# A change to a kernel

A Trainium2 kernel in raw Bass. Each change is traced through the code before it is run; then its result is given, and at the end why.

## The inputs

From the reference program:

~~~python
D_MODEL = 2048
BATCH = 1
SEQ = 256
DEPTH = 1
D_MIX = D_MODEL
SB_HEAD_DIM = 64
SB_WIDTH = D_MIX // 4
SB_HEADS = SB_WIDTH // SB_HEAD_DIM
SSM_WIDTH = D_MIX // 4
SSM_GROUP_CH = 16
SSM_GROUPS = SSM_WIDTH // SSM_GROUP_CH
SSM_STATE = 64
DIFF_WIDTH = D_MIX - SB_WIDTH - SSM_WIDTH
DIFF_HEAD_DIM = 64
DIFF_V_DIM = 2 * DIFF_HEAD_DIM
DIFF_HEADS = DIFF_WIDTH // DIFF_V_DIM
IN_COLS = 3 * SB_WIDTH + SSM_WIDTH + 3 * DIFF_WIDTH
N_GROUPS = 4
EXPERTS_PER_GROUP = 8
N_EXPERTS = N_GROUPS * EXPERTS_PER_GROUP
TOP_K_IN_GROUP = 2
D_EXPERT = D_MODEL // 4
Q_BLOCK = 128
EPS = 1e-6
kernel_name = 'hybrid_sb_s5_diffattn_hmoe'
~~~

The reference program's inputs, by name, type and shape:

~~~text
x: float32 [1, 256, 2048]
norm_mix_g: float32 [1, 2048]
w_in: float32 [1, 2048, 5120]
sb_norm_g: float32 [1, 512]
ssm_lam_re: float32 [1, 32, 64]
ssm_lam_im: float32 [1, 32, 64]
ssm_b_re: float32 [1, 32, 64, 16]
ssm_b_im: float32 [1, 32, 64, 16]
ssm_c_re: float32 [1, 32, 16, 64]
ssm_c_im: float32 [1, 32, 16, 64]
ssm_d: float32 [1, 32, 16]
ssm_log_dt: float32 [1, 32]
ssm_w_glu: float32 [1, 512, 512]
ssm_b_glu: float32 [1, 512]
ssm_norm_g: float32 [1, 512]
diff_lq1: float32 [1, 64]
diff_lk1: float32 [1, 64]
diff_lq2: float32 [1, 64]
diff_lk2: float32 [1, 64]
diff_subln_g: float32 [1, 128]
w_out: float32 [1, 2048, 2048]
norm_ffn_g: float32 [1, 2048]
router_group_w: float32 [1, 2048, 4]
router_group_b: float32 [1, 4]
router_expert_w: float32 [1, 4, 2048, 8]
router_expert_b: float32 [1, 4, 8]
expert_w1: float32 [1, 32, 2048, 512]
expert_w3: float32 [1, 32, 2048, 512]
expert_w2: float32 [1, 32, 512, 2048]
final_norm_g: float32 [2048]
~~~

## The kernel

This version passes the check below. Parts that the changes do not touch are left out, as marked.

~~~python
import concourse.bass as bass
from concourse import mybir
from contextlib import ExitStack
import math
D = 2048
T = 256
P = 128
TB = T // P
DC = D // P
SBW = D // 4
SBH = SBW // 64
SSW = D // 4
# ... lines 13 to 16 left out
NG, EPG = 4, 8
NE = NG * EPG
# ... lines 19 to 26 left out
SLOTS_B = 6
SLOT = 32
IOTA = 64
QE = P // SLOT
QG = 8
HG = QG // QE
ITERS = NE // QE
GROUPS = NE // QG
BANKS, BANKS_0 = (0, 1, 5), (1, 5, 6)
EXTRA = 16
ITEMS = NE + EXTRA
# ... lines 38 to 45 left out
UNITS_A = 2 * NB + len(OUT_UNITS)
ROWS = 8 * UNITS_A
# ... lines 48 to 64 left out
def build(nc, x, norm_mix_g, w_in, sb_norm_g, lam_re, lam_im, b_re, b_im, c_re, c_im, ssm_d, log_dt,
          w_glu, b_glu, ssm_norm_g, lq1, lk1, lq2, lk2, subln_g, w_out, norm_ffn_g,
          rg_w, rg_b, re_w, re_b, e_w1, e_w3, e_w2, final_g, out):
    F = mybir.dt.float32
    BF = mybir.dt.bfloat16
    I32 = mybir.dt.int32
# ... lines 71 to 73 left out
    ds = bass.ds
    ctx = ExitStack()
    with ctx:
        def sb(name, shape, dt=F):
            return ctx.enter_context(nc.sbuf_tensor(name, shape, dt))
        def sem(name):
            return ctx.enter_context(nc.semaphore(name))
# ... lines 81 to 85 left out
        reg_t = sb("reg_t", [P, DC * T])
# ... lines 87 to 95 left out
        reg_s = sb("reg_s", [P, 4096])
# ... lines 97 to 99 left out
        y_hi_t = nc.alloc_sbuf_tensor_at("y_hi_t", [P, D], R, offset=reg_t_at)
        y_lo_t = nc.alloc_sbuf_tensor_at("y_lo_t", [P, D], R, offset=reg_t_at + 4 * 2048)
        h_hi = nc.alloc_sbuf_tensor_at("h_hi", [P, TB, DC, P], R, offset=reg_d_at)
        h_lo = nc.alloc_sbuf_tensor_at("h_lo", [P, TB, DC, P], R, offset=reg_d_at + 4 * 4096)
        selS = nc.alloc_sbuf_tensor_at("selS", [P, TB, QG, SLOT], R, offset=reg_s_at + 4 * 3136)
        ident_r = nc.alloc_sbuf_tensor_at("ident_r", [P, P], R, offset=reg_s_at + 4 * 3712)
        def slot(s):
# ... lines 107 to 114 stand in the diff
            return slot(s).rearrange("p (c n) -> p c n", n=D)
        def v3(ap, b):
            return ap.rearrange("p (a b) -> p a b", b=b)
# ... lines 118 to 196 left out
        ring_in = [sem(f"ring_in{i}") for i in range(SLOTS_B)]
        row_hi = sem("row_hi")
        row_lo = sem("row_lo")
# ... lines 200 to 206 stand in the diff
        c_in = sem("c_in")
# ... lines 208 to 284 left out
        rk_ready = sem("rk_ready")
# ... lines 286 to 294 stand in the diff
        e_gev = sem("e_gev")
        e_gs = sem("e_gs")
        e_gsev = sem("e_gsev")
        e_st = sem("e_st")
        e_stev = sem("e_stev")
        e_a1 = sem("e_a1")
        e_a3 = sem("e_a3")
        e_hT = sem("e_hT")
# ... lines 303 to 305 left out
        e_ylo = sem("e_ylo")
        e_comb = sem("e_comb")
# ... lines 308 to 317 left out
        lg = v3(reg_s[:, 2048:2048 + 2 * 36], 36)
        sel = v3(reg_s[:, 2128:2128 + 2 * NE], NE)
        selb = reg_s[:, 2256:2256 + NE].bitcast(BF).rearrange("p (b e) -> p b e", e=NE)
        x_p = v3(reg_s[:, 2288:2288 + 2 * NE], NE)
        rtmp = reg_s[:, 2352:2352 + 256]
# ... lines 323 to 329 stand in the diff
        x_d = reg_s[:, 2888:2920].rearrange("p (b r q) -> p b r q", b=2, r=2)
        x_m = reg_s[:, 3000:3032].rearrange("p (b r q) -> p b r q", b=2, r=2)
        x_w = reg_s[:, 2608:2640].rearrange("p (b r q) -> p b r q", b=2, r=2)
        ids = reg_s[:, 2688:2688 + ITEMS].bitcast(I32)
        c_int = reg_s[:, 2960:2960 + NE].bitcast(I32)
        x_id = reg_s[:, 2640:2640 + ITEMS]
        iota_q = reg_s[:, 3840:3840 + QG * SLOT]
        x_t = v3(reg_t[:, 2048:2048 + ITEMS * NE], NE)
        r_ = lambda o, w: v3(rtmp[:, o:o + 2 * w], w)
        r_gm, r_m1, r_m2, r_mx, r_gs, r_dn, r_w1, r_w2 = (r_(2 * i, 1) for i in range(8))
        r_tp, r_el, r_e1, r_e2, r_s8, r_g8, r_t8 = (r_(16 + 16 * i, EPG) for i in range(7))
        r_goh, r_xg, r_ex, r_desc = r_(128, NG), r_(136, 5), r_(146, 5), rtmp[:, 156:164]
        r_big = rtmp[:, 164:228].rearrange("p (b k e) -> p b k e", b=2, e=EPG)
        r_d1, r_d2, r_lt, r_dw = (r_(228 + 2 * i, 1) for i in range(4))
        q_ = lambda o: reg_s[:, o:o + 64].rearrange("p (b k e) -> p b k e", b=2, e=EPG)
        k_ = lambda o: reg_s[:, o:o + 8].rearrange("p (b k) -> p b k", b=2)
# ... lines 346 to 354 left out
        hs = reg_y[:, 3072:3072 + EC * SLOT]
        hT = v3(reg_y[:, 3328:3328 + EC * SLOT], SLOT)
        h_sq_t = reg_s[:, 0:2048].rearrange("p (k b n) -> p k b n", k=2, b=TB)
        def h_columns(b, k):
            return xt[:, b, 512 * k:512 * k + 512].rearrange("p (q c) -> p c q", c=DC)
        fg = slot(slot_of(0))[:, 0:D]
        junk = reg_y[:, 0:2048]
# ... lines 362 to 369 stand in the diff
        out_v = out.rearrange("o (b p) d -> p (o b) d", p=P)
# ... lines 371 to 374 left out
        def _(sp):
            for b in range(TB):
                sp.dma_start(xt[:, b, :], x_v[:, b, :]).then_inc(x_in[b], 16)
            sp.dma_start(spar[:, 0, :], lam_re.rearrange("l (j h) n -> (l j) (h n)", h=2)).then_inc(lam_in, 16)
            sp.dma_start(spar[:, 1, :], lam_im.rearrange("l (j h) n -> (l j) (h n)", h=2)).then_inc(lam_in, 16)
            sp.dma_start(dt2[:, :], log_dt.rearrange("l (j h) -> (l j) h", h=2)).then_inc(lam_in, 16)
            sp.dma_start(prow[:, 0, :], norm_mix_g.rearrange("l (c p) -> (l c) p", p=P)).then_inc(par_in, 16)
            sp.dma_start(prow[:, 1, :], norm_ffn_g.rearrange("l (c p) -> (l c) p", p=P)).then_inc(par_in, 16)
            for i, r in enumerate((sb_norm_g, ssm_norm_g, b_glu)):
                sp.dma_start(prow[4 * i:4 * i + 4, 2, :], r.rearrange("l (c p) -> (l c) p", p=P)).then_inc(par_in, 16)
            sp.dma_start(prow[12:16, 2, :], ssm_d.rearrange("l (q g) c -> (l q) (g c)", q=4)).then_inc(par_in, 16)
            sp.dma_start(prow[0:1, 3, :], subln_g).then_inc(par_in, 16)
            def later_parameters():
                for k, (cn, c) in enumerate(((cnat, c_re), (cnat2, c_im))):
                    cv = c.rearrange("l (q g) c n -> (l g c) q n", q=4)
                    for d in range(2):
                        sp.dma_start(cn[:, :, d, :], cv).then_inc(c_in, 16)
                for i, r in enumerate((lq1, lk1, lq2, lk2)):
                    sp.dma_start(lamv[:, i, :], r.broadcast_to([P, 64])).then_inc(lq_in, 16)
# ... lines 394 to 396 left out
                sp.dma_start(rw[:, :, 0:NG], rg_w.rearrange("l (c p) e -> p (l c) e", p=P)).then_inc(rw_in, 16)
                sp.dma_start(g_rows[:, :], norm_ffn_g.rearrange("l (p c) -> p (l c)", p=P)).then_inc(gr_in, 16)
                sp.dma_start(rbias[:, 0:NG], rg_b.broadcast_to([P, NG])).then_inc(rw_in, 16)
                sp.dma_start(rbias[:, NG:], re_b.rearrange("l g e -> l (g e)").broadcast_to([P, NE])).then_inc(rw_in, 16)
            for n in range(UNITS_A):
# ... lines 402 to 408 left out
                if n >= SLOTS_A:
                    if 8 * (n - SLOTS_A + 1) <= R0:
                        sp.wait_ge(row_used, 8 * (n - SLOTS_A + 1))
                    else:
                        sp.wait_ge(row_lo, 8 * (n - SLOTS_A + 1) - R0)
                dst = slot(s).rearrange("p (c n) -> p c n", n=src.shape[-1])
                if n == 0:
                    sp.dma_start(dst[:, 0:4, :], src[:, 0:4, :]).then_inc(w0_in, 16)
                    sp.dma_start(dst[:, 4:8, :], src[:, 4:8, :]).then_inc(ring_in[s], 16)
                else:
                    sp.dma_start(dst, src).then_inc(ring_in[s], 16)
                if n == 1:
                    later_parameters()
                if n == 12:
                    sp.wait_ge(sy_used, ST)
                    for b in range(TB):
                        sp.dma_start(xt[:, b, :], x_v[:, b, :]).then_inc(x2_in, 16)
# ... lines 426 to 432 stand in the diff
            item(0, 0)
# ... lines 434 to 440 stand in the diff
                sp.wait_ge(f_out, 4 * (1 - b) + c1)
                w = slice(512 * c0, 512 * c1)
                sp.dma_start(out_v[:, b, w], xt[:, b, w]).then_inc(f_st, 16)
            sp.wait_ge(f_st, 16 * len(parts))
        @block.gpsimd
        def _(g):
# ... lines 447 to 451 left out
            G = nc.gpsimd
# ... lines 453 to 473 left out
            G.tensor_copy(iota_s[:, :], iota_i).then_inc(cst, 1)
            G.memset(bnat[:, :, :, :], 0.0).then_inc(b_zero, 1)
# ... lines 476 to 482 left out
            G.memset(ph[:, 1, :, 0:1], 0.0).then_inc(k_zero, 1)
            row = [R0]
            def lows(done):
                while row[0] < min(done + BUFS, ROWS):
# ... lines 487 to 489 left out
                    G.tensor_tensor(w_lo[:, i % BUFS, :], unit(u % SLOTS_A)[:, c, :], w_hi[:, i % BUFS, :], ALU.subtract).then_inc(row_lo, 1)
                    row[0] += 1
                g.wait_ge(row_lo, row[0] - R0)
            def x_low(chunks):
                for c in chunks:
                    g.wait_ge(row_used, R0 - DC + X_ORDER.index(c) + 1)
                    G.tensor_tensor(act_lo[:, c, :], act_x[:, c, :], act_hi[:, c, :], ALU.subtract).then_inc(x_lo, 1)
# ... lines 497 to 500 left out
            lows(ROWS)
# ... lines 502 to 517 stand in the diff
            cp = ACT.Copy
            half = D // 2
# ... lines 520 to 524 left out
            A.activation(x_sqr[:, 1, 0:half], xt[:, 1, 0:half], ACT.Square, accum_out=rmsc[:, 14:15]).then_inc(xsum, 1)
# ... lines 526 to 532 left out
            def highs(done):
                while row[0] < min(done + BUFS, ROWS):
# ... lines 535 to 538 left out
                    if i - R0 >= BUFS:
                        a.wait_ge(row_used, i - BUFS + 1)
                    A.activation(w_hi[:, i % BUFS, :], unit(u % SLOTS_A)[:, c, :], cp).then_inc(row_hi, 1)
                    row[0] += 1
            def evac(n_):
                kind, i, _c = BLOCKS[n_]
                highs(16 * (n_ + 1))
                a.wait_ge(row_used, 16 * (n_ + 1))
# ... lines 547 to 562 left out
            a.wait_ge(tr_done, DC // 2)
# ... lines 564 to 580 left out
            a.wait_ge(tr_evac_v, DC)
# ... lines 582 to 660 left out
            def y_high(k):
                a.wait_ge(row_used, 16 * (NB - 1) + 4 * k + 4)
# ... lines 663 to 702 left out
            def h_evac(n_):
                a.wait_ge(tr_done, DC // 2 + n_ + 1)
# ... lines 705 to 733 left out
            def a_silu(n_):
                a.wait_ge(e_hT, n_ + 1)
# ... lines 736 to 780 stand in the diff
                a.wait_ge(f_rs, 3 - 2 * b)
                A.activation(rmsc[:, 4 + b:5 + b], rmsc[:, 2 + b:3 + b], ACT.Sqrt).then_inc(f_rt, 1)
        @block.vector
        def _(v):
# ... lines 785 to 806 left out
            half = D // 2
# ... lines 808 to 937 left out
            def s_pair(p):
# ... lines 939 to 965 left out
                V.tensor_tensor(flat[1], s_df[:, 0, 1, :], s_df[:, 1, 0, :], ALU.subtract).then_inc(s_state, 1)
# ... lines 967 to 1019 left out
            def df_diff(h):
# ... lines 1021 to 1029 left out
                V.scalar_tensor_tensor(df_a[:, P:3 * P], df_p1[0], ri[:, 2:3], df_t[:, P:3 * P],
                                       ALU.mult, ALU.subtract).then_inc(d_a, 1)
# ... lines 1032 to 1035 left out
            def y_low(k):
                v.wait_ge(y_hi, k + 1)
                w = slice(4 * k, 4 * k + 4)
                V.tensor_tensor(act_lo[:, w, :], yT[:, w, :], act_hi[:, w, :], ALU.subtract).then_inc(y_lo, 1)
# ... lines 1040 to 1051 left out
                df_diff(h)
            v.wait_ge(nrt, 4)
# ... lines 1054 to 1059 stand in the diff
                v.wait_ge(hp_hi, TB * (k + 1))
                for b in range(TB):
                    V.tensor_tensor(h_lo[:, b, :, 32 * k:32 * k + 32], h_columns(b, k), h_hi[:, b, :, 32 * k:32 * k + 32],
                                    ALU.subtract).then_inc(hp_lo, 1)
            v.wait_ge(x2_in, 16 * TB)
            for k in range(4):
                v.wait_ge(row_used, rows_out((5, 5, 6, 8)[k]))
# ... lines 1067 to 1071 left out
            v.wait_ge(tr_done, DC)
# ... lines 1073 to 1135 left out
            first = x_c.unsqueeze(1).broadcast_to([P, TB, NE])
# ... lines 1137 to 1140 left out
            def step(ins, g_, k):
                ins.then_inc(sel_step, 1)
                v.wait_ge(sel_step, g_ * 6 + k)
            def select_slots(g_, nq):
                w = nq * SLOT
                out = [selS[:, b, 0:nq, :].rearrange("p q s -> p (q s)") for b in range(TB)]
                for b in range(TB):
                    last = V.tensor_scalar(out[b], iota_q[:, 0:w], x_r[:, b, 0:1], None, ALU.is_equal)
                step(last, g_, 2)
                for b in range(TB):
                    last = V.scalar_tensor_tensor(out[b], iota_q[:, 0:w], x_r[:, b, 1:2], out[b], ALU.is_equal, ALU.add)
                last.then_inc(e_sel, 1)
            def select_weights(g_, nq):
                o4 = [P, TB, 2, nq]
                d, m, w = (t[:, :, :, 0:nq] for t in (x_d, x_m, x_w))
                base = iota_q[:, 0:nq * SLOT:SLOT].unsqueeze(1).unsqueeze(1).broadcast_to(o4)
                step(V.tensor_tensor(d, x_r.unsqueeze(3).broadcast_to(o4), base, ALU.subtract), g_, 3)
                step(V.tensor_scalar(m, d, 0.0, None, ALU.is_ge), g_, 4)
                step(V.scalar_tensor_tensor(m, d, float(SLOT), m, ALU.is_lt, ALU.mult), g_, 5)
                step(V.tensor_tensor(w, m, x_g.unsqueeze(3).broadcast_to(o4), ALU.mult), g_, 6)
# ... lines 1161 to 1167 stand in the diff
                                     ALU.is_ge))
                link(V.reduce_sum(x_id, x_t, axis=AX))
                V.tensor_scalar(ids, x_id, float(NE - 1), None, ALU.min).then_inc(rk_ready, 1)
            def gates():
                v.wait_ge(rt_e, 1)
                ex2 = r_ex[:, :, NG:NG + 1]
                link(V.reduce_sum(r_gs, r_ex[:, :, 0:NG], axis=AX))
                link(V.scalar_tensor_tensor(r_dn, ex2, 1.0, r_gs, ALU.add, ALU.mult))
                link(V.reciprocal(r_w1, r_dn))
                V.tensor_scalar(r_lt, r_d1, 0.0, None, ALU.is_lt)
                link(V.tensor_tensor(r_w2, r_w1, ex2, ALU.mult))
                link(V.tensor_tensor(r_dw, r_w1, r_w2, ALU.subtract))
                link(V.tensor_tensor(r_dw, r_dw, r_lt, ALU.mult))
                V.tensor_tensor(x_g[:, :, 0:1], r_w2, r_dw, ALU.add)
                link(V.tensor_tensor(x_g[:, :, 1:2], r_w1, r_dw, ALU.subtract))
                rms2 = rmsc[:, 10:12].unsqueeze(2)
# ... lines 1184 to 1190 stand in the diff
            v.sem_inc(e_h, 1)
            v.wait_ge(rt_m, 1)
            v.sem_inc(e_acc, 1)
            v.wait_ge(gr_in, 16)
            def v_gather(g_, nq, banks=BANKS, ms=range(DC // 2)):
                w = nq * SLOT
                for m in ms:
                    v.wait_ge(e_gath, g_ * 8 + m + 1)
                    V.tensor_tensor(xeT[m // 4][:, 2 * (m % 4):2 * (m % 4) + 2, 0:w],
                                    v3(psb[banks[m % 3]][:, :], QG * SLOT)[:, :, 0:w],
                                    g_rows[:, 2 * m:2 * m + 2].unsqueeze(2).broadcast_to([P, 2, w]), ALU.mult).then_inc(e_gev, 1)
            def v_gates(g_):
                v.wait_ge(e_gs, g_ + 1)
# ... lines 1204 to 1210 stand in the diff
            def v_hidden(n_):
                v.wait_ge(e_silu, n_ + 1)
                V.tensor_tensor(hT[:, :, :], v3(psb[2][:, EC * SLOT:2 * EC * SLOT], SLOT), v3(hs, SLOT), ALU.mult).then_inc(e_h, 1)
            def v_down(n_, q):
                for k in range(4):
                    v.wait_ge(e_yhi, n_ * 4 + k + 1)
                    w = slice(512 * k, 512 * k + 512)
                    V.tensor_tensor(y_lo_t[SLOT * q:SLOT * q + SLOT, w], psb[3][SLOT * k:SLOT * k + SLOT, :],
                                    y_hi_t[SLOT * q:SLOT * q + SLOT, w], ALU.subtract).then_inc(e_ylo, 1)
            def v_add(i_, ks):
                for k in ks:
                    b, c = k // 4, k % 4
                    v.wait_ge(e_comb, i_ * 8 + k + 2)
                    w = slice(512 * c, 512 * c + 512)
                    V.tensor_tensor(xt[:, b, w], psb[6 + k % 2][:, :], xt[:, b, w], ALU.add).then_inc(e_acc, 1)
# ... lines 1226 to 1292 stand in the diff
                v.wait_ge(f_sq, 2 - b)
# ... lines 1294 to 1310 left out
        def _(pe):
# ... lines 1312 to 1350 left out
            def c_transpose(k):
                if k == 0:
                    pe.wait_ge(c_in, 16 * 4)
                    pe.wait_ge(tr_evac_v, DC)
# ... lines 1355 to 1386 left out
            def project(part):
# ... lines 1388 to 1393 left out
                for cc in (2 * (part % 8), 2 * (part % 8) + 1):
                    if 16 * n_ + cc < R0:
                        native_row(n_, cc, banks).then_inc(row_used, 1)
                        continue
                    w = next_row()
                    if 16 * n_ + cc < R0 + DC:
                        pe.wait_ge(x_lo, X_ORDER.index(cc) + 1)
                    x_ = act_hi[:, cc, :], act_lo[:, cc, :]
# ... lines 1402 to 1408 left out
                    last.then_inc(row_used, 1)
# ... lines 1410 to 1549 left out
            def out_rows(n_, which=range(8)):
                for i in which:
                    cc, o = OUT_UNITS[n_][i]
                    if cc == 0:
                        pe.wait_ge(*((pj_evac, NB - 1), (pj_evac, NB), (d_y, DFH), (h_add, 2))[o])
# ... lines 1555 to 1561 stand in the diff
                    last.then_inc(row_used, 1)
# ... lines 1563 to 1572 left out
            out_span(DF_ROWS[-1], DF_SUMS)
# ... lines 1574 to 1580 stand in the diff
                    if m >= 2:
# ... lines 1582 to 1604 left out
            h_transpose(2)
# ... lines 1606 to 1612 stand in the diff
            h_logits(3)
# ... lines 1614 to 1618 left out
            M(at[1][:, 0:NE], before_b[:, :], selb[:, 0, :], start=True, stop=True)
            M(at[1][:, NE:2 * NE], before_b[:, :], selb[:, 1, :], start=True, stop=False)
            M(at[1][:, NE:2 * NE], ones_b[:, :], selb[:, 0, :], start=False, stop=True)
            M(at[2][:, 0:NE], ones_b[:, :], selb[:, 0, :], start=True, stop=False)
# ... lines 1623 to 1631 stand in the diff
                for c in chunks:
                    bank, o = psb[banks[c // 2 % 3]], c % 2 * QG * SLOT
                    if c >= 6 and c % 2 == 0:
                        pe.wait_ge(e_gev, g_ * 8 + c // 2 - 2)
                    k = 0
                    for part in (h_hi, h_lo):
                        for b in range(TB):
                            last = M(bank[:, o:o + w], part[:, b, c, :], selS[:, b, 0:nq, :].rearrange("p q s -> p (q s)"),
                                     start=k == 0, stop=k == 3)
                            k += 1
                    if c % 2 == 1:
                        last.then_inc(e_gath, 1)
            def gates(g_, nq):
                pe.wait_ge(e_selw, g_ + 1)
                for q in range(nq):
                    for b in range(TB):
                        for k in range(QE):
                            last = M(psb[7][SLOT * k:SLOT * k + SLOT, 2 * q:2 * q + 2], selS[:, b, q, :].bitcast(F), rg[:, b, q, :],
                                     start=b == 0 and q == 0, stop=b == 1, skip_group_check=True)
# ... lines 1651 to 1663 stand in the diff
                    for f in range(EC):
                        o = SLOT * (EC * m + f)
                        last = M(psb[2][:, o:o + SLOT], src[:, f * P:(f + 1) * P], stack[:, :],
# ... lines 1667 to 1679 stand in the diff
                down_half(n_, 0)
                down_half(n_, 1)
            def combine(i_, ks):
                for k in ks:
                    b, c = k // 4, k % 4
                    w = slice(512 * c, 512 * c + 512)
                    if k >= 2:
                        pe.wait_ge(e_acc, i_ * 8 + k)
                    M(psb[6 + k % 2][:, :], selT[:, b * P:b * P + P], y_hi_t[:, w], start=True, stop=False)
                    M(psb[6 + k % 2][:, :], selT[:, b * P:b * P + P], y_lo_t[:, w], start=False, stop=True).then_inc(e_comb, 1)
            def slots_to_rows(i_, h):
                for b in range(TB):
# ... lines 1692 to 1761 stand in the diff
                last = M(psb[FIN_BANK[0, c]][:, :], ident_r[:, :], h_hi[:, 0, 0:4, :].rearrange("p c t -> p (c t)"), start=True, stop=True)
            last.then_inc(f_clear, 1)
            down(n_last)
            def last_combine(b, c):
                w = slice(512 * c, 512 * c + 512)
                pe.wait_ge(e_ylo, n_last * 4 + c + 1)
# ... lines 1768 to 1772 left out
                M(psb[FIN_BANK[b, c]][:, :], selT[:, b * P:b * P + P], y_lo_t[:, w], start=False, stop=True,
                  skip_group_check=True).then_inc(e_comb, 1)
# ... lines 1775 to 1799 left out
~~~

## The check

Each version is built for the chip and then run in the instruction-level simulator with its race detector on. The run must end, and the outputs must be finite and agree with the reference within bounds. A version can fail by a data race, a semaphore race, a deadlock, NaN or inf, wrong values, a read of memory that it has not written, or a refusal by the build. The simulator fills memory that was never written with NaN and refuses most reads of bytes that still belong to an earlier tile.

## Change 1, to the kernel above

~~~diff
--- before.py
+++ after.py
@@ -107,8 +107,8 @@
             return ring4[:, s * UW:(s + 1) * UW] if s < 4 else reg_e[:, (s - 4) * UW:(s - 3) * UW]
         def slot_of(j):
             return (j + 4) % SLOTS_B
-        def used(n_, k):
-            return n_ * 6 + SLOTS_B + k
+        def used(n_):
+            return n_ * 2 + 4
         def unit(s):
             return slot(s).rearrange("p (c n) -> p c n", n=512)
         def unit2(s):
@@ -200,7 +200,9 @@
         row_used = sem("row_used")
         y_hi = sem("y_hi")
         y_lo = sem("y_lo")
-        slot_free = sem("slot_free")
+        w1_free = sem("w1_free")
+        w3_free = sem("w3_free")
+        w2_free = sem("w2_free")
         x_in = [sem(f"x_in{i}") for i in range(2)]
         lam_in = sem("lam_in")
         par_in = sem("par_in")
@@ -286,9 +288,10 @@
         hp_hi = sem("hp_hi")
         hp_lo = sem("hp_lo")
         id_r = sem("id_r")
-        e_in = sem("e_in")
+        w1_in = sem("w1_in")
+        w3_in = sem("w3_in")
+        w2_in = sem("w2_in")
         e_sel = sem("e_sel")
-        sel_clear = sem("sel_clear")
         sel_step = sem("sel_step")
         e_selw = sem("e_selw")
         e_gath = sem("e_gath")
@@ -323,7 +326,7 @@
         x_n = reg_s[:, 2768:2768 + NE]
         x_cc = reg_s[:, 2800:2800 + NE + 1]
         x_c, x_e = x_cc[:, 0:NE], x_cc[:, 1:NE + 1]
-        n_extra = reg_s[:, 2872:2873].bitcast(I32)
+        n_more = reg_s[:, 2872:2873].bitcast(I32)
         x_one = reg_s[:, 688:688 + NE]
         x_r = v3(reg_s[:, 2876:2880], 2)
         x_g = v3(reg_s[:, 2880:2884], 2)
@@ -362,8 +365,8 @@
         fin = dfc[:, 0, 0:8]
         FIN_BANK = {(1, 0): 0, (1, 1): 1, (1, 2): 6, (1, 3): 7, (0, 0): 2, (0, 1): 5, (0, 2): 4, (0, 3): 3}
         FIN_ORDER = [(1, 0), (1, 1), (1, 2), (1, 3), (0, 0), (0, 1), (0, 2), (0, 3)]
-        def combined(extra, b, c):
-            return (extra + (ITERS - 1)) * 8 + FIN_ORDER.index((b, c)) + 2
+        def combined(more, b, c):
+            return (more + ITERS) * 8 + FIN_ORDER.index((b, c)) + 2
         w_in_u = w_in.rearrange("l (c p) n -> p (l c) n", p=P)
         w_out_u = w_out.rearrange("l (c p) n -> p (l c) n", p=P)
         x_v = x.rearrange("o (b p) d -> p (o b) d", p=P)
@@ -426,7 +429,7 @@
             def item(n_, e):
                 for k in range(6):
                     s = slot_of(k)
-                    sp.wait_ge(slot_free, n_ * 6 + k + 1)
+                    sp.wait_ge((w1_free, w3_free, w2_free)[k // 2], n_ * 2 + k % 2 + 1)
                     w = (w1_v, w3_v, w2_v)[k // 2]
                     src = w[:, ds(e, 1), k % 2, :, :]
                     sp.dma_start(unit(s) if k < 4 else unit2(s), src.rearrange("p e c n -> p (e c) n")).then_inc(ring_in[s], 16)
@@ -434,7 +437,7 @@
             sp.wait_ge(rk_ready, 1)
             with sp.Fori(1, NE) as e:
                 item(sp.value_load(c_int[0:1, ds(e, 1)], min_val=1, max_val=ITEMS - 1), e)
-            sp.wait_ge(slot_free, (sp.value_load(n_extra[0:1, 0:1], min_val=1, max_val=EXTRA - 1) + NE) * 6 + 1)
+            sp.wait_ge(w1_free, sp.value_load(n_more[0:1, 0:1], min_val=0, max_val=EXTRA - 2) * 2 + (2 * (NE + 1) + 1))
             sp.dma_start(fg, final_g.unsqueeze(0).broadcast_to([P, D])).then_inc(fg_in, 16)
             parts = [(1, 0, 2), (1, 2, 4), (0, 0, 2), (0, 2, 3), (0, 3, 4)]
             for b, c0, c1 in parts:
@@ -502,16 +505,35 @@
             g.wait_ge(hp_hi, 4 * TB)
             for b in range(TB):
                 G.tensor_tensor(h_lo[:, b, :, 96:128], h_columns(b, 3), h_hi[:, b, :, 96:128], ALU.subtract).then_inc(hp_lo, 1)
-            def item_landed(e):
-                for k in range(6):
+            def landed(signal, k0, e):
+                for k in (k0, k0 + 1):
                     s = slot_of(k)
                     base = 16 * (UNITS_A // SLOTS_A) if s < SLOTS_A else 0
                     g.wait_ge(ring_in[s], e * 16 + base + 16)
-                    g.sem_inc(e_in, 1)
-            item_landed(0)
+                    g.sem_inc(signal, 1)
+            def expert(n_):
+                return g.value_load(ids[0:1, ds(n_, 1)], min_val=0, max_val=NE - 1)
+            landed(w1_in, 0, 0)
+            landed(w3_in, 2, 0)
             g.wait_ge(rk_ready, 2)
-            with g.Fori(1, ITEMS) as i_:
-                item_landed(g.value_load(ids[0:1, ds(i_, 1)], min_val=0, max_val=NE - 1))
+            more = g.value_load(n_more[0:1, 0:1], min_val=0, max_val=EXTRA - 2)
+            with g.Fori(0, more + 1) as x_:
+                landed(w2_in, 4, expert(x_))
+                e = expert(x_ + 1)
+                landed(w1_in, 0, e)
+                landed(w3_in, 2, e)
+            with g.Fori(0, GROUPS) as it:
+                for q in range(1, QG):
+                    n_ = it * QG + more + (q + 1)
+                    e = expert(n_)
+                    landed(w1_in, 0, e)
+                    landed(w2_in, 4, expert(n_ - 1))
+                    landed(w3_in, 2, e)
+                n_ = it * QG + more + (QG + 1)
+                landed(w2_in, 4, expert(n_ - 1))
+                e = expert(n_)
+                landed(w1_in, 0, e)
+                landed(w3_in, 2, e)
         @block.scalar
         def _(a):
             A = nc.scalar
@@ -736,45 +758,52 @@
                 a.wait_ge(e_h, n_ + 1)
                 A.activation(hs, psb[2][:, 0:EC * SLOT], ACT.Silu).then_inc(e_silu, 1)
             def a_up(g_, n_, q):
-                a.wait_ge(slot_free, used(n_, 2))
+                a.wait_ge(w1_free, used(n_))
                 a.wait_ge(e_hT, n_ + 1)
                 a.wait_ge(e_gsev, g_ + 1)
                 A.activation(v3(a1, P), psb[0][:, :].rearrange("p (q f) -> p f q", f=EC), cp,
                              scale=g_slot[:, q, 0:1]).then_inc(e_a1, 1)
             def a_down(i_, n_, q):
-                a.wait_ge(slot_free, used(n_, 6))
+                a.wait_ge(w2_free, used(n_))
                 a.wait_ge(e_comb, i_ * 8 + 1)
                 for k in range(4):
                     A.activation(y_hi_t[SLOT * q:SLOT * q + SLOT, 512 * k:512 * k + 512],
                                  psb[3][SLOT * k:SLOT * k + SLOT, :], cp).then_inc(e_yhi, 1)
-            def a_items(i_, g_, n0, h, nq):
-                for q in range(nq):
-                    a_up(g_, n0 + q, QE * h + q)
-                    a.wait_ge(e_hT, n0 + q + 2)
-                    a_silu(n0 + q)
-                    a_down(i_, n0 + q, q)
-            with a.Fori(0, GROUPS) as it:
-                for h in range(HG):
-                    a_items(it * HG + h, it, it * QG + QE * h, h, QE)
+            def a_hidden(n_):
+                a.wait_ge(e_hT, n_ + 2)
+                a_silu(n_)
+            def a_group(i0, g_, n0, tail=False):
+                for q in range(QG):
+                    a_up(g_, n0 + q, q)
+                    if q:
+                        a_down(i0 + (q - 1) // QE, n0 + (q - 1), (q - 1) % QE)
+                    a_hidden(n0 + q)
+                if not tail:
+                    a_down(i0 + (HG - 1), n0 + (QG - 1), QE - 1)
+            a_up(0, 0, 0)
+            a_hidden(0)
             a.wait_ge(rk_ready, 1)
-            extra = a.value_load(n_extra[0:1, 0:1], min_val=1, max_val=EXTRA - 1)
-            with a.If(extra > 1):
-                with a.Fori(0, extra - 1) as x_:
-                    a_items(x_ + ITERS, x_ + GROUPS, x_ + NE, 0, 1)
-            n_last = extra + (NE - 1)
-            a_up(extra + (GROUPS - 1), n_last, 0)
-            a.wait_ge(e_hT, n_last + 2)
-            a_silu(n_last)
+            more = a.value_load(n_more[0:1, 0:1], min_val=0, max_val=EXTRA - 2)
+            with a.If(more > 0):
+                with a.Fori(0, more) as x_:
+                    a_down(x_, x_, 0)
+                    a_up(x_ + 1, x_ + 1, 0)
+                    a_hidden(x_ + 1)
+            a_down(more, more, 0)
+            with a.Fori(0, GROUPS - 1) as it:
+                a_group(it * HG + more + 1, it + more + 1, it * QG + more + 1)
+            a_group(more + ((GROUPS - 1) * HG + 1), more + GROUPS, more + ((GROUPS - 1) * QG + 1), tail=True)
+            n_last = more + NE
             A.activation(dfc[:, 1, 0:1], lam_s[:, 6:7], ACT.Sqrt)
-            i_last = extra + (ITERS - 1)
+            i_last = more + ITERS
             a.wait_ge(e_acc, i_last * 8 + 1)
             a.wait_ge(e_a3, n_last + 1)
             for c in range(4):
                 A.activation(psb[FIN_BANK[1, c]][:, :], xt[:, 1, 512 * c:512 * c + 512], cp).then_inc(f_resa, 1)
-            a_down(i_last, n_last, 0)
+            a_down(i_last, n_last, QE - 1)
             for b in (1, 0):
                 for c in range(4):
-                    a.wait_ge(e_comb, combined(extra, b, c))
+                    a.wait_ge(e_comb, combined(more, b, c))
                     w = slice(512 * c, 512 * c + 512)
                     last = A.activation(junk[:, w], psb[FIN_BANK[b, c]][:, :], ACT.Square, accum_out=fin[:, 4 * b + c:4 * b + c + 1])
                 last.then_inc(f_sq, 1)
@@ -1054,6 +1083,7 @@
             df_norm(4, 4).then_inc(ny, 1)
             y_low(3)
             V.memset(x_cc[:, 0:1], 0.0)
+            V.memset(selS[:, :, 1:QE, :].bitcast(F), 0.0)
             for k in range(QG * SLOT // IOTA):
                 V.tensor_scalar(iota_q[:, IOTA * k:IOTA * k + IOTA], iota_s[:, :], float(IOTA * k + 1), None, ALU.add)
             def h_low(k):
@@ -1161,7 +1191,7 @@
                 V.tensor_tensor(rg[:, :, 0:nq, 1], w[:, :, 0, :], w[:, :, 1, :], ALU.add).then_inc(e_selw, 1)
             def first_items():
                 V.tensor_copy(c_int, x_c)
-                V.tensor_scalar(n_extra, x_e[:, NE - 1:NE], float(NE), 1.0, ALU.subtract, ALU.max).then_inc(rk_ready, 1)
+                V.tensor_scalar(n_more, x_e[:, NE - 1:NE], float(NE + 1), 0.0, ALU.subtract, ALU.max).then_inc(rk_ready, 1)
             def item_experts():
                 o8 = [P, ITEMS, NE]
                 link(V.tensor_tensor(x_t, iota_s[:, 0:ITEMS].unsqueeze(2).broadcast_to(o8), x_e.unsqueeze(1).broadcast_to(o8),
@@ -1184,7 +1214,7 @@
                 V.tensor_copy(rg[:, :, :, 0], rms2.broadcast_to([P, TB, QG]))
                 link(V.tensor_tensor(x_g, x_g, rms2.broadcast_to([P, TB, 2]), ALU.mult))
             v.sem_inc(sel_step, 1)
-            select_slots(0, QG)
+            select_slots(0, 1)
             first_items()
             V.reduce_sum(r_xg[:, :, NG:NG + 1], k_g, axis=AX)
             V.reduce_sum(r_d1, k_i, axis=AX).then_inc(rt_m, 1)
@@ -1204,7 +1234,7 @@
                 V.tensor_copy(lamv[:, 3, 0:2 * QG], psb[7][:, 0:2 * QG]).then_inc(e_gsev, 1)
                 v.wait_ge(e_gsev, g_ + 1)
             def v_up(n_, q):
-                v.wait_ge(slot_free, used(n_, 4))
+                v.wait_ge(w3_free, used(n_))
                 v.wait_ge(e_hT, n_ + 1)
                 V.tensor_scalar(v3(a3, P), psb[1][:, :].rearrange("p (q f) -> p f q", f=EC), g_slot[:, q, 1:2], None,
                                 ALU.mult).then_inc(e_a3, 1)
@@ -1226,67 +1256,73 @@
             def v_turned(i_):
                 v.wait_ge(e_st, i_ + 1)
                 V.tensor_copy(selT[:, :], psb[5][:, 0:T]).then_inc(e_stev, 1)
-            def next_group(g_, nq):
-                step(V.tensor_scalar(x_r, x_r, float(nq * SLOT), None, ALU.subtract), g_, 1)
+            def next_group(g_, past, nq):
+                step(V.tensor_scalar(x_r, x_r, float(past * SLOT), None, ALU.subtract), g_, 1)
                 select_slots(g_, nq)
                 select_weights(g_, nq)
-            def v_items(i_, n0, h, nq, first=False):
-                if not first:
-                    v_add(i_ - 1, (0, 1, 2, 3))
-                v_up(n0, QE * h)
-                if not first:
-                    v_add(i_ - 1, (4, 5))
-                v_hidden(n0)
-                if first:
-                    item_experts()
-                else:
-                    v_add(i_ - 1, (6, 7))
+            def v_item(i_, n_, q):
+                v_add(i_ - 1, (0, 1, 2, 3))
+                v_up(n_, q)
+                v_add(i_ - 1, (4, 5))
+                v_hidden(n_)
+                v_add(i_ - 1, (6, 7))
                 v_turned(i_)
-            def v_others(g_, n0, h, last=False, tail=False):
-                v_down(n0, 0)
-                for q in range(1, QE):
-                    v_up(n0 + q, QE * h + q)
-                    v_hidden(n0 + q)
-                    if last and q == QE - 1:
-                        if tail:
-                            v_gather(g_ + 1, 1)
-                            V.memset(selS[:, :, 1:QE, :].bitcast(F), 0.0).then_inc(sel_clear, 1)
-                        else:
-                            v_gather(g_ + 1, QG)
-                        v_gates(g_ + 1)
-                    v_down(n0 + q, q)
-            def v_group(g_, first=False, tail=False):
-                for h in range(HG):
-                    n0 = g_ * QG + QE * h
-                    v_items(g_ * HG + h, n0, h, QE, first and h == 0)
-                    if h == HG - 1:
-                        next_group(g_ + 1, QG)
-                    v_others(g_, n0, h, h == HG - 1, tail)
-            v_gather(0, QG, BANKS_0, range(0, 5))
+            def v_item_behind(i_, n_, q):
+                v_down(n_ - 1, QE - 1)
+                v_add(i_ - 1, (0, 1))
+                v_up(n_, q)
+                v_add(i_ - 1, (2, 3))
+                v_hidden(n_)
+                v_add(i_ - 1, (4, 5, 6, 7))
+                v_turned(i_)
+            def v_group(i0, g_, n0, tail=False):
+                for q in range(QG):
+                    n_ = n0 + q
+                    if q == 0:
+                        v_item(i0, n_, 0)
+                    elif q % QE == 0:
+                        v_item_behind(i0 + q // QE, n_, q)
+                    else:
+                        v_down(n_ - 1, q % QE - 1)
+                        v_up(n_, q)
+                        v_hidden(n_)
+                    if q == QG - QE and not tail:
+                        next_group(g_ + 1, QG, QG)
+                if not tail:
+                    v_gather(g_ + 1, QG)
+                    v_gates(g_ + 1)
+                    v_down(n0 + (QG - 1), QE - 1)
+            v_gather(0, 1, BANKS_0, range(0, 5))
             gates()
-            select_weights(0, QG)
-            v_gather(0, QG, BANKS_0, range(5, DC // 2))
+            select_weights(0, 1)
+            v_gather(0, 1, BANKS_0, range(5, DC // 2))
             v_gates(0)
-            v_group(0, first=True)
-            with v.Fori(1, GROUPS - 1) as it:
-                v_group(it)
-            v_group(GROUPS - 1, tail=True)
-            extra = v.value_load(n_extra[0:1, 0:1], min_val=1, max_val=EXTRA - 1)
-            with v.If(extra > 1):
-                with v.Fori(0, extra - 1) as x_:
-                    v_items(x_ + ITERS, x_ + NE, 0, 1)
-                    next_group(x_ + (GROUPS + 1), 1)
-                    v_gather(x_ + (GROUPS + 1), 1)
-                    v_gates(x_ + (GROUPS + 1))
-                    v_down(x_ + NE, 0)
-            i_last, n_last = extra + (ITERS - 1), extra + (NE - 1)
-            v_items(i_last, n_last, 0, 1)
+            v_up(0, 0)
+            v_hidden(0)
+            item_experts()
+            v_turned(0)
+            more = v.value_load(n_more[0:1, 0:1], min_val=0, max_val=EXTRA - 2)
+            with v.If(more > 0):
+                with v.Fori(0, more) as x_:
+                    next_group(x_ + 1, 1, 1)
+                    v_gather(x_ + 1, 1)
+                    v_gates(x_ + 1)
+                    v_down(x_, 0)
+                    v_item(x_ + 1, x_ + 1, 0)
+            next_group(more + 1, 1, QG)
+            v_gather(more + 1, QG)
+            v_gates(more + 1)
+            v_down(more, 0)
+            with v.Fori(0, GROUPS - 1) as it:
+                v_group(it * HG + more + 1, it + more + 1, it * QG + more + 1)
+            v_group(more + ((GROUPS - 1) * HG + 1), more + GROUPS, more + ((GROUPS - 1) * QG + 1), tail=True)
+            n_last = more + NE
             def v_residual(c):
                 V.tensor_copy(psb[FIN_BANK[0, c]][:, :], xt[:, 0, 512 * c:512 * c + 512]).then_inc(f_resv, 1)
             v.wait_ge(f_clear, 1)
             for c in range(3):
                 v_residual(c)
-            v_down(n_last, 0)
+            v_down(n_last, QE - 1)
             v.wait_ge(e_ylo, n_last * 4 + 4)
             v_residual(3)
             def f_mean(b):
@@ -1555,7 +1591,7 @@
                     w = next_row()
                     pe.wait_ge(y_lo, cc // 4 + 1)
                     if n_ >= len(OUT_UNITS) - SLOTS_A and i == 7:
-                        pe.sem_inc(slot_free, 1)
+                        pe.sem_inc(w3_free, 1)
                     for b in range(TB):
                         last = products(out_bank(o, b)[:, :], [t[:, cc, b * P:(b + 1) * P] for t in (act_hi, act_lo)], w,
                                         cc == 0, cc == DC - 1)
@@ -1574,7 +1610,7 @@
             df_sums(1)
             out_span(DF_SUMS, 32)
             pe.wait_ge(ny, 4)
-            pe.sem_inc(slot_free, 2)
+            pe.sem_inc(w1_free, 2)
             def h_transpose(k):
                 pe.wait_ge(h_add, TB * (k + 1))
                 for m in (2 * k, 2 * k + 1):
@@ -1606,7 +1642,7 @@
             h_logits(1)
             out_rows(7)
             pe.wait_ge(row_used, ROWS)
-            pe.sem_inc(slot_free, 2)
+            pe.sem_inc(w2_free, 2)
             h_logits(2, (0, 1))
             h_transpose(3)
             h_logits(2, (2, 3))
@@ -1623,9 +1659,6 @@
             M(at[2][:, 0:NE], ones_b[:, :], selb[:, 1, :], start=False, stop=True).then_inc(rk_done, 1)
             pe.sem_inc(e_hT, 1)
             pe.sem_inc(e_comb, 1)
-            def landed(n_, k):
-                pe.wait_ge(e_in, n_ * 6 + k + 1)
-                return slot_of(k)
             def gather(g_, nq, banks=BANKS, chunks=range(DC)):
                 w = nq * SLOT
                 pe.wait_ge(e_sel, g_ + 1)
@@ -1651,13 +1684,14 @@
                 last.then_inc(e_gs, 1)
             def up(n_, q, m, halves):
                 for half in halves:
-                    s = landed(n_, 2 * m + half)
+                    s = slot_of(2 * m + half)
+                    pe.wait_ge((w1_in, w3_in)[m], n_ * 2 + half + 1)
                     for c in range(8):
                         cc = 8 * half + c
                         i = c % QE
                         last = M(psb[m][SLOT * i:SLOT * i + SLOT, :], xeT[half][:, c, SLOT * q:SLOT * q + SLOT], unit(s)[:, c, :],
                                  start=cc < QE, stop=cc >= DC - QE)
-                    last.then_inc(slot_free, 1)
+                    last.then_inc((w1_free, w3_free)[m], 1)
             def turn(n_):
                 for m, (ready, src) in enumerate(((e_a1, a1), (e_a3, a3))):
                     pe.wait_ge(ready, n_ + 1)
@@ -1667,13 +1701,14 @@
                                  start=True, stop=True)
                 last.then_inc(e_hT, 1)
             def down_half(n_, half):
-                s = landed(n_, 4 + half)
+                s = slot_of(4 + half)
+                pe.wait_ge(w2_in, n_ * 2 + half + 1)
                 for f in range(2):
                     for i in range(4):
                         last = M(psb[3][SLOT * i:SLOT * i + SLOT, :], hT[:, 2 * half + f, :],
                                  unit2(s)[:, f, 512 * i:512 * i + 512],
                                  start=half == 0 and f == 0, stop=half == 1 and f == 1)
-                last.then_inc(slot_free, 1)
+                last.then_inc(w2_free, 1)
             def down(n_):
                 pe.wait_ge(e_h, n_ + 2)
                 pe.wait_ge(e_ylo, n_ * 4)
@@ -1692,70 +1727,78 @@
                     last = M(psb[5][:, b * P:b * P + P], selS[:, b, QE * h:QE * h + QE, :].rearrange("p q s -> p (q s)"),
                              ident_r[:, :], start=True, stop=True)
                 last.then_inc(e_st, 1)
-            def pe_up(i_, g_, n0, h, first=False):
-                if h == 0:
-                    pe.wait_ge(e_gev, g_ * 8 + 8)
-                up(n0, QE * h, 0, (1,) if first else (0, 1))
-                if not first:
-                    pe.wait_ge(e_stev, i_)
-                    pe.wait_ge(e_ylo, n0 * 4)
-                    if h == 0:
-                        pe.wait_ge(e_gsev, g_ + 1)
-                    combine(i_ - 1, (0, 1))
-                up(n0, QE * h, 1, (0,))
-                if not first:
-                    combine(i_ - 1, (2, 3))
-                up(n0, QE * h, 1, (1,))
-                if not first:
-                    combine(i_ - 1, (4, 5))
-                turn(n0)
-                if not first:
-                    combine(i_ - 1, (6, 7))
+            def pe_item(i_, g_, n_):
+                pe.wait_ge(e_gev, g_ * 8 + 8)
+                up(n_, 0, 0, (0, 1))
+                pe.wait_ge(e_stev, i_)
+                pe.wait_ge(e_ylo, n_ * 4)
+                pe.wait_ge(e_gsev, g_ + 1)
+                combine(i_ - 1, (0, 1))
+                up(n_, 0, 1, (0,))
+                combine(i_ - 1, (2, 3))
+                up(n_, 0, 1, (1,))
+                combine(i_ - 1, (4, 5))
+                turn(n_)
+                combine(i_ - 1, (6, 7))
+                slots_to_rows(i_, 0)
+            def pe_item_behind(i_, n_, h):
+                up(n_, QE * h, 0, (0, 1))
+                down(n_ - 1)
+                up(n_, QE * h, 1, (0,))
+                pe.wait_ge(e_stev, i_)
+                pe.wait_ge(e_ylo, n_ * 4)
+                combine(i_ - 1, (0, 1))
+                up(n_, QE * h, 1, (1,))
+                combine(i_ - 1, (2, 3))
+                turn(n_)
+                combine(i_ - 1, (4, 5, 6, 7))
                 slots_to_rows(i_, h)
-            def next_gather(i_, g_):
+            def next_gather(i_, g_, nq):
                 pe.wait_ge(e_stev, i_)
-                gather(g_, QG)
-            def next_gates(i_, g_, nq):
+                gather(g_, nq)
                 pe.wait_ge(e_acc, i_ * 8 - 7)
                 gates(g_, nq)
-            def pe_items(i_, g_, n0, h, first=False, last=False, tail=False):
-                pe_up(i_, g_, n0, h, first)
-                down(n0)
-                for q in range(1, QE):
+            def pe_group(i0, g_, n0, tail=False):
+                for q in range(QG):
                     n_ = n0 + q
-                    up(n_, QE * h + q, 0, (0, 1))
-                    up(n_, QE * h + q, 1, (0, 1))
-                    turn(n_)
-                    if last and q == QE - 1:
-                        next_gather(i_ + 1, g_ + 1)
-                        next_gates(i_ + 1, g_ + 1, 1 if tail else QG)
-                    down(n_)
-            def pe_group(g_, first=False, tail=False):
-                for h in range(HG):
-                    pe_items(g_ * HG + h, g_, g_ * QG + QE * h, h, first and h == 0, h == HG - 1, tail)
+                    if q == 0:
+                        pe_item(i0, g_, n_)
+                    elif q % QE == 0:
+                        pe_item_behind(i0 + q // QE, n_, q // QE)
+                    else:
+                        up(n_, q, 0, (0, 1))
+                        down(n_ - 1)
+                        up(n_, q, 1, (0, 1))
+                        turn(n_)
+                if not tail:
+                    next_gather(i0 + HG, g_ + 1, QG)
+                    down(n0 + (QG - 1))
             keep_clock(3, psb[7], xt[:, 0, 0:512])
             pe.wait_ge(hp_lo, 4 * TB)
             pe.wait_ge(id_r, 1)
-            gather(0, QG, BANKS_0, range(0, 10))
+            gather(0, 1, BANKS_0, range(0, 10))
             pe.wait_ge(e_gev, 4)
             up(0, 0, 0, (0,))
-            gather(0, QG, BANKS_0, range(10, DC))
-            gates(0, QG)
-            pe_group(0, first=True)
-            with pe.Fori(1, GROUPS - 1) as it:
-                pe_group(it)
-            pe_group(GROUPS - 1, tail=True)
-            pe.wait_ge(sel_clear, 1)
+            gather(0, 1, BANKS_0, range(10, DC))
             pe.wait_ge(rk_ready, 1)
-            extra = pe.value_load(n_extra[0:1, 0:1], min_val=1, max_val=EXTRA - 1)
-            with pe.If(extra > 1):
-                with pe.Fori(0, extra - 1) as x_:
-                    pe_up(x_ + ITERS, x_ + GROUPS, x_ + NE, 0)
-                    next_gather(x_ + (ITERS + 1), x_ + (GROUPS + 1))
-                    next_gates(x_ + (ITERS + 1), x_ + (GROUPS + 1), 1)
-                    down(x_ + NE)
-            i_last, n_last = extra + (ITERS - 1), extra + (NE - 1)
-            pe_up(i_last, extra + (GROUPS - 1), n_last, 0)
+            more = pe.value_load(n_more[0:1, 0:1], min_val=0, max_val=EXTRA - 2)
+            gates(0, 1)
+            pe.wait_ge(e_gev, 8)
+            up(0, 0, 0, (1,))
+            up(0, 0, 1, (0, 1))
+            turn(0)
+            slots_to_rows(0, 0)
+            with pe.If(more > 0):
+                with pe.Fori(0, more) as x_:
+                    next_gather(x_ + 1, x_ + 1, 1)
+                    down(x_)
+                    pe_item(x_ + 1, x_ + 1, x_ + 1)
+            next_gather(more + 1, more + 1, QG)
+            down(more)
+            with pe.Fori(0, GROUPS - 1) as it:
+                pe_group(it * HG + more + 1, it + more + 1, it * QG + more + 1)
+            pe_group(more + ((GROUPS - 1) * HG + 1), more + GROUPS, more + ((GROUPS - 1) * QG + 1), tail=True)
+            i_last, n_last = more + ITERS, more + NE
             pe.wait_ge(e_h, n_last + 2)
             pe.wait_ge(e_stev, i_last + 1)
             for c in range(3):
~~~

### Trace

**1. The hunks in order.**
- `used(n_) = n_*2 + 4`; `slot_free` is split into `w1_free`/`w3_free`/`w2_free`, and `e_in` into `w1_in`/`w3_in`/`w2_in`; `sel_clear` goes.
- `n_extra` becomes `n_more`, same word 2872 of `reg_s`; `combined` uses `more + ITERS`.
- SP: `item` waits per weight; the `fg` threshold changes.
- GpSimd: new `landed` order with `ids` loads.
- ScalarE: `a_group`, with `a_down` one item behind `a_up`.
- VectorE: early memset of `selS[:, :, 1:QE, :]`; group 0 has one item; then `more` single items; then four groups of 8.
- TensorE: the same reordering, `down(n_ - 1)` between the two `up`s; banks 0 to 3 and 5 to 7.

**2. Item count.** `n_more = max(total - 33, 0)`; the program runs 1 + `more` + 32 items, so indices 0 to `more + 32`. With 512 token choices and at least one item per expert, extra items number at most 15: total 47, `more` = 14 = `EXTRA - 2`. Could a total of 32 break? Then item 32 is a dummy; `ids` clips to 31, whose weights stay loaded, and no token matches. Iterations run 0..`more`, then two per group: `i_last = more + 8`, as written.

**3. Free counters.** The passing code's `used(n_, k) = n_*6 + 6 + k` implies six initial increments: 2 after `ny`, 2 after `ROWS`, hence 2 from `out_rows`. `SLOTS_A` is in a left-out line; that total makes it 2. New starts are therefore 2 each. Item n's `up` of w1 ends at 2 + 2(n+1) = 2n+4 = `used(n)`. SP wants 2n+1 for half 0: item n-1's half 0 ends at 2 + 2(n-1) + 1 = 2n+1. The slots agree: k = 0,1 are slots 4,5; k = 2,3 slots 0,1; k = 4,5 slots 2,3. `fg` overwrites slot 4 at `2*more + 67`, and the last item's half 0 gives 2 + 2(`more`+32) + 1 = 2`more`+67. Exact.

**4. Landed signals.** Item 0 gives w1, w3. The loop to `more` gives w2 of 0..`more` and w1, w3 of 1..`more`+1. Groups: q = 1 gives item `more`+2; the last `n_` is 24 + `more` + 9 = `more`+33, one past the last item. Out of bounds? With `more` = 14 it is 47, the last word of `ITEMS` = 48. Does it hang? Its id is clipped to 31, already landed, so two surplus increments follow and no wait uses them. All increments of each semaphore come from one queue in order.

**5. Order against TensorE.** Inside a group GpSimd signals w1(n), w2(n-1), w3(n); TensorE does `up(n,0)`, `down(n-1)`, `up(n,1)`. At a group's end it is w2(n-1), w1, w3, and TensorE does `next_gather`, `down`, `pe_item`. SP loads w1, w3, w2 per expert: w2(e) needs `down` of the previous item, while w1(e) and w3(e) are already issued by then. No cycle.

**6. One item behind: buffers.** Trip n at q = 1. `a_up(n)`, then `a_down(n-1)`, then `a_hidden(n)`; VectorE: `v_down(n-1)`, `v_up(n)`, `v_hidden(n)`. Can `v_hidden(n)` overwrite `hT` while `down(n-1)` reads it? It waits on `e_silu`, after `turn(n)`, which follows `down(n-1)`; the Trainium skill's TensorE page says matmuls start and complete in program order. Bank 2: `turn(n+1)` waits for `e_a1` and `e_a3`, which follow `a_silu(n)` and `v_hidden(n)` on their queues. Bank 3: `down` waits `e_ylo >= 4n`. Banks 0 and 1: `turn(n)` waited for both evacuations before the next `up`.

**7. `pe_item_behind`, q = 4.** After `down(n-1)` TensorE waits `e_stev >= i` and `e_ylo >= 4n`; VectorE does `v_down(n-1)` first, so this is met. `combine(i-1,(2,3))` needs adds 0 and 1, issued before `v_up`. `combine` k = 4,5 need adds 2,3, before `v_hidden`; k = 6,7 need adds 4,5, after `v_hidden`, whose `turn` precedes. `a_down(i0+1, n0+4, 0)` waits `e_comb >= 8(i0+1)+1`, all of `combine(i0)`, issued at q = 4. No deadlock; `y_hi_t` is not overwritten early.

**8. Gathers.** `next_gather(i0+2)` waits `e_stev >= i0+2`, given by `v_turned(i0+1)`, and `e_acc >= 8*i0+9`, all adds of `i0`, done in `v_item_behind`. So banks 5 and 7 are free. For singles: `e_acc >= 8x+1`, adds through x-1. `next_group` at q = 4 rewrites `selS` after `v_turned(i0+1)`, which waits for `e_st` of `slots_to_rows(i0+1, 1)`, the last reader. `sel_step`: 1 at start, 6 after group 0, 7 = 1*6+1 next. The single gather writes columns 0..31 of each half, and `v_gather(…, 1)` reads exactly those.

**9. `v_gates(0)` copies 16 columns, but `gates(0, 1)` writes 2.** Are columns 2..15 of bank 7 written? `keep_clock(3, psb[7], xt[:, 0, 0:512])` runs first with a 512-column operand; its body is left out. Only columns 0,1 of `g_slot` serve q = 0.

**10. The single items.** `slots_to_rows(0, 0)` reads `selS` q = 0..3; q = 1..3 are the early memset's zeros. Are they ordered for TensorE? `gather` waits `e_sel`, raised by a later VectorE instruction; the queue is strict FIFO, and the passing selection also signals only the last of its two writes. Printed `reg_s` users after the memset (among them `x_d`, `x_m`, `iota_q`, `ident_r` at 3712) miss 3136..3647. `x_cc` (2800) and `iota_q` (3840) are written at the same place, on either side; what last used the bytes between is left out.

**11. `combine(0)` multiplies rows 32..127 of `y_hi_t` and `y_lo_t`, not yet written as y.** Zero times NaN would be NaN. These bytes are `reg_t`. `item_experts` fills words 2048..3583 with 0 or 1 on all partitions before `v_turned(0)`, and `combine(0)` waits for that through `e_stev >= 1`. Words 0..2047 and 3584..4095 hold what the earlier phase left; `reg_t` is `[P, DC * T]`, sized as a transposed activation, but its writers are left out. Nothing printed leaves a non-finite value there, so this remains the open risk.

**12. Who orders `n_more`?** SP, TensorE and ScalarE wait `rk_ready >= 1`, GpSimd 2. VectorE's own load has no such wait, but follows `v_turned(0)`, whose `e_st` TensorE raises after its `rk_ready` wait.

**13. Tail.** `down(n_last)` follows the `e_ylo >= 4*n_last` wait, met by `v_down` at q = 7. Rows 96..127 use `QE - 1` on both ScalarE and VectorE. The `f_clear` matmuls into banks 2, 5 and 4 wait `e_h >= n_last+2` and `e_stev >= i_last+1`, both met. ScalarE writes banks 0, 1, 6, 7 after `e_acc >= 8*i_last+1` and `e_a3 >= n_last+1`. `combined` starts at 8*i_last+2, the first last combine.

**14. Weighing.** Every count, wait order and bank closes. The riskiest new access is step 11's stale rows, masked by the memset zeros and partly covered by `e_stev` after `item_experts`. Register pressure from sixteen GpSimd loads per loop body cannot be judged here. The forecast is that it passes.

Verdict before the run: it passes the check (chance of passing: 77 in 100).

### Result

The version read memory that it had not written, or went out of bounds.

~~~text
RuntimeError: Attempt to read data for sbuf tensor y_hi_t_54 (id: 18) accessed memory that's potentially conflicting with
  - act_hi_49 (line 90, 
~~~

## Trying a fix

Step 11 found these bytes but not the rule that fails them: `combine(0)` reads `y_hi_t` in rows 32 to 127, which the message, cut after "line 90,", ties to `act_hi`. Zeros written through `y_hi_t` and `y_lo_t` after `item_experts()`, before `v_turned(0)`, are needed.

~~~diff
--- before.py
+++ after.py
@@ -1301,4 +1301,6 @@
             v_hidden(0)
             item_experts()
+            V.memset(y_hi_t[:, :].bitcast(F), 0.0)
+            V.memset(y_lo_t[:, :].bitcast(F), 0.0)
             v_turned(0)
             more = v.value_load(n_more[0:1, 0:1], min_val=0, max_val=EXTRA - 2)
~~~

Both tensors now own finite zeros in every row. `e_stev` of `v_turned(0)` orders the writes before `next_gather`, hence before `down(0)`, `a_down` and `combine(0)`; `x_t` has been reduced by then. No count or space total changes. The risks are another left-out user of `reg_t` still live at that point, and a later fault that the refused read hid. The ordering is strong enough to favour a pass. Chance of passing: 82 in 100.

The patched version passed the check.

The run confirms that zeros written under both names before `v_turned(0)` let the first `combine` through; no run tested the `y_lo_t` line alone, nor the patched version on a chip. The patch gives the rows that the check refused an owner. If the leftover words are finite, the zero rows of `selS` already keep them out of the result, so the patch then changes what the check accepts and not what the program computes. That `act_hi` shares these bytes is taken from the message: its declaration and the last writes to them are left out, so the printed code does not prove that the leftovers are finite. The message names `y_hi_t` only, so that the `y_lo_t` line is needed is read from the code. The patch puts two more full-height VectorE writes ahead of `v_turned(0)`, work that TensorE's wait on `e_stev` now sits behind. `y_hi_t` could be cleared before `item_experts()`, since `x_t` starts at word 2048.

## Why change 1 failed

The check's own rule decides the case: most reads of bytes that still belong to an earlier tile are refused, this matmul's read of `y_hi_t` among them, whatever value they hold. Before the change, iteration 0 ran `QE` = 4 items, q = 0 to 3, so `a_down` and `v_down` had written all four blocks of 32 rows before the first combine. With one item, only the q = 0 block is written.

On a chip, not run, likely only the checker objects: `selS[:, :, 1:QE, :]` is zero, so the leftover rows, if finite activations, add nothing.

The trace in hindsight. Step 11 reached the right operand but asked the wrong question of it: "Zero times NaN would be NaN." It treated finite leftover bytes as good enough and left the rest as an "open risk". The declaration of `y_hi_t` at `offset=reg_t_at`, the q = 0 slice in `a_down`, and the full-row `y_hi_t[:, w]` in `combine` were all printed.

The same step counted `item_experts` as partial cover for `y_lo_t`. There `x_t` is a view of `reg_t`, so that write is made under another name. The patched version keeps the view and writes `y_lo_t` after it.

Step 14 then said that every count, wait order and bank closes and called the stale rows masked by zeros, which answers for arithmetic but not for ownership. The counter sums in steps 2 to 4 recount correctly, except that step 4's surplus is four increments, two each on `w1_in` and `w3_in`; no wait uses them, so the slip is harmless.

To carry over. When a change fills fewer rows of an overlaid buffer before a matmul that still reads all of them, check that every row was written under the name being read. A zero selector hides finite leftovers from the result, but not from this ownership check.
